# A change to a kernel

A Trainium2 kernel in raw Bass. Each change is traced through the code before it is run; then its result is given, and at the end why.

## The inputs

From the reference program:

~~~python
D_MODEL = 1024
BATCH = 1
SEQ = 512
DEPTH = 1
GLA_HEADS = 4
GLA_DK = 128
GLA_DV = 256
GLA_GATE_RANK = 16
GLA_GATE_NORM = 16.0
GLA_CHUNK = 64
SWA_HEADS = 16
SWA_KV_HEADS = 4
SWA_HEAD_DIM = 64
SWA_WINDOW = 128
SWA_BLOCK = 128
ROPE_THETA = 500000.0
ROPE_DIM = SWA_HEAD_DIM // 4
PEER_HEADS = 8
PEER_NKEYS = 128
PEER_EXPERTS = PEER_NKEYS * PEER_NKEYS
PEER_QDIM = 256
PEER_TOPK = 16
PEER_TOKEN_BLOCK = 128
NORM_EPS = 1e-6
GLA_KW = GLA_HEADS * GLA_DK
GLA_VW = GLA_HEADS * GLA_DV
SWA_QW = SWA_HEADS * SWA_HEAD_DIM
SWA_KVW = SWA_KV_HEADS * SWA_HEAD_DIM
IN_SPLITS = (GLA_KW, GLA_KW, GLA_VW, GLA_VW, GLA_GATE_RANK, SWA_QW, SWA_KVW, SWA_KVW, D_MODEL, D_MODEL)
IN_WIDTH = sum(IN_SPLITS)
IN_SPLIT_POINTS = tuple(int(v) for v in np.cumsum(IN_SPLITS)[:-1])
N_HEADS_A = 8
HEAD_DIM_A = 64
ROPE_DIM_A = HEAD_DIM_A // 4
NOPE_DIM_A = HEAD_DIM_A - ROPE_DIM_A
KV_RANK = 128
IDX_HEADS = 8
IDX_DIM = 32
IDX_ROPE_DIM = IDX_DIM // 4
TOPK_MAX = 256
N_HEADS_B = 8
def setup_inputs(seed=0):
    out = dict(first_inputs(seed))
    for name, value in second_inputs(seed + 1).items():
        if name != "x":
            out[name + "_2"] = value
    return out
def setup_inputs(seed=0):
    import zlib
    import numpy as np
    out = dict(_drawn_inputs(seed))
    spreads = {}
    factors = {'norm_mix_g': 3.385,
     'b_gk': 3.519,
     'gla_norm_g': 6.246,
     'q_norm_g': 8.0,
     'k_norm_g': 8.0,
     'attn_sinks': 64.0,
     'norm_ffn_g': 8.0,
     'w_peer_q': 3.375,
     'peer_sub_keys': 3.372,
     'peer_u': 3.667,
     'peer_v': 3.343,
     'g_mix_2': 3.458,
     'g_kv_2': 28.946,
     'g_out_a_2': 64.0,
     'g_out_b_2': 64.0,
     'g_ffn_2': 37.198}
    for name, (base, spread) in spreads.items():
        noise = np.random.default_rng([zlib.crc32(name.encode()), seed]).standard_normal(out[name].shape)
        drawn = base * np.exp(spread * noise) if base else spread * noise
        out[name] = jnp.asarray(drawn.astype(out[name].dtype))
    for name, factor in factors.items():
        out[name] = (out[name] * factor).astype(out[name].dtype)
    return out
~~~

## The kernel

This version passes the check below. Parts that the changes do not touch are left out, as marked.

~~~python
from contextlib import ExitStack
import numpy as np
import concourse.bass as bass
from concourse import mybir
F32 = mybir.dt.float32
F32R = mybir.dt.float32r
F16 = mybir.dt.float16
I32 = mybir.dt.int32
U32 = mybir.dt.uint32
ALU = mybir.AluOpType
ACT = mybir.ActivationFunctionType
AX = mybir.AxisListType
T, D = 512, 1024
NB = T // 128
NC = D // 128
EPS = 1e-6
NEG = -1e30
GONE = -3e38
# ... lines 19 to 22 left out
UNIT = 2048
ND = T - 128
GATE = 2.0 ** 15
def const_table():
    p = np.arange(128)
    cols, at = [], {}
# ... lines 29 to 56 left out
        self.sem, self.points, self.n = sem, points, 0
    def up(self, *names, by=1):
        self.n += by
        for name in names:
            self.points[name] = (self.sem, self.n)
        return by
    def now(self):
        return self.sem, self.n
class Waits:
    def __init__(self, engine):
        self.engine, self.seen = engine, {}
    def wait_ge(self, sem, value):
        if value > self.seen.get(id(sem), 0):
            self.engine.wait_ge(sem, value)
            self.seen[id(sem)] = value
# ... lines 72 to 76 left out
def build(nc, inp, out, at, gbuf, hbuf, xbuf, mod_d):
    with ExitStack() as ctx:
        ncst = sum(n for _, n in at.values())
        cst = ctx.enter_context(nc.sbuf_tensor("cst", [128, ncst], F32))
        Xt = ctx.enter_context(nc.sbuf_tensor("xres", [128, NB * D], F32))
        Hh = ctx.enter_context(nc.sbuf_tensor("ht_hi", [128, NC * T], F32R))
        Hl = ctx.enter_context(nc.sbuf_tensor("ht_lo", [128, NC * T], F32R))
        ring = ctx.enter_context(nc.sbuf_tensor("ring", [128, R * UNIT], F32))
        parts = ctx.enter_context(nc.sbuf_tensor("parts", [128, 2 * 2 * UNIT], F32R))
        SCR = 26632
# ... lines 87 to 92 stand in the diff
        def steps(name):
            if name not in all_steps:
                all_steps[name] = Steps(ctx.enter_context(nc.semaphore(name)), points)
            return all_steps[name]
        def at_point(*name):
            return points[name] if counted else points.get(name, (None, 0))
        counted = False
        P, A, V, G = steps("pe_done"), steps("act_done"), steps("dve_done"), steps("pool_done")
        dm_x = [steps(f"x_landed{b}") for b in range(NB)]
        dm_cst = steps("constants_landed")
        dm_slot = [steps(f"unit_landed{i}") for i in range(R)]
        dm_h = [steps(f"h_kept{i}") for i in range(2)]
        dm_g = [steps(f"g_stored{i}") for i in range(2)]
        dm_gl = [steps(f"g_landed{i}") for i in range(3)]
        dm_hl = [steps(f"h_landed{i}") for i in range(2)]
        dm_mw = [steps(f"ada_landed{i}") for i in range(2)]
        dm_rows = [steps(f"rows_landed{i}") for i in range(5)]
        dm_xs = [steps(f"x_stored{b}") for b in range(NB)]
        dm_out = [steps(f"out_stored{b}") for b in range(NB)]
        def c(name):
            o, n = at[name]
            return cst[:, o:o + n]
        def at_(o, n):
            assert o + n <= SCR
            return scr[:, o:o + n]
# ... lines 118 to 120 left out
        def bc(ap, shape):
            return ap.broadcast_to(shape)
        def row(name):
            return inp[name] if len(inp[name].shape) == 1 else inp[name].rearrange("o d -> (o d)")
        X = Xt[:, :].rearrange("p (b d) -> p b d", b=NB)
# ... lines 126 to 128 left out
        one = c("one")
        bank_of, user, held, turn = {}, {}, set(), [0]
        def psum(key):
            b = bank_of.get(key, 0)
            return PSt[:, b * 512:(b + 1) * 512]
# ... lines 134 to 188 left out
        before = dict(zip(split_units[2:], split_units))
# ... lines 190 to 216 left out
        def cview(v, n):
            return v[:, 0:NC * n].rearrange("p (c n) -> p c n", c=NC)
# ... lines 219 to 222 left out
        def matmuls(e, ps, pairs, *names):
            n = len(pairs)
            for i, (l, r) in enumerate(pairs):
                ins = e.matmul(ps, l, r, start=(i == 0), stop=(i == n - 1))
# ... lines 227 to 240 left out
        def transposes(e, w, key, srcs, *names):
            ps = bank(w, key)
            for j, src in enumerate(srcs):
                ins = e.transpose(ps[:, j * 128:(j + 1) * 128], src, ident)
            ins.then_inc(P.sem, P.up(("ps", key), *names))
# ... lines 246 to 272 left out
        class Norm:
# ... lines 274 to 303 left out
            def dve(self, e, w):
                w.wait_ge(*at_point(*self.ready))
                w.wait_ge(*at_point("rstd", self.tag))
                for b in range(NB):
# ... lines 308 to 312 left out
                    ins = e.scalar_tensor_tensor(out=h, in0=X[:, b, :], scalar=self.ss[:, b:b + 1], in1=self.gain,
                                                 op0=ALU.mult, op1=ALU.mult)
                    if self.shift is not None:
                        ins.then_inc(V.sem, V.up())
                        w.wait_ge(*V.now())
                        ins = e.tensor_tensor(h, h, self.shift, ALU.add)
# ... lines 319 to 328 left out
        def sp_load_x(e, w):
            for b in range(NB):
                e.dma_start(X[:, b, :], inp["x"][0, b * 128:(b + 1) * 128, :]).then_inc(
                    dm_x[b].sem, dm_x[b].up(("x", b), by=16))
        def sp_row(e, name, dst, src):
            s = steps(name)
            e.dma_start(dst, src.partition_broadcast(128)).then_inc(s.sem, s.up((name,), by=16))
        def sp_small(e, name, dst, src):
            s = steps(name)
            e.dma_start(dst, src).then_inc(s.sem, s.up((name,), by=16))
# ... lines 339 to 341 left out
        QT, KT, BT, A1, A2, A3, A4 = [heads(2048 * i) for i in range(7)]
# ... lines 343 to 350 left out
        gn = at_(24720, 256)
# ... lines 352 to 406 stand in the diff
                V.sem, V.up(("free", key), ("mod_done", part)))
        def ada_turn(e, w):
            for part in range(2):
                w.wait_ge(*at_point("mod_done", part))
            ps = bank(w, ("modt",))
            e.transpose(ps[0:48, 0:128], md, ident).then_inc(P.sem, P.up(("ps", ("modt",))))
        U = number
        def gla_sp(e, w):
            w.wait_ge(*at_point("turned", "n1", NB - 1))
            w.wait_ge(*at_point("ht", "n1"))
            s = steps("gla_small_landed")
            e.dma_start(WK[0:16, :], flat2("w_gk2")).then_inc(s.sem, s.up(by=16))
            e.dma_start(WK[16:17, :], inp["b_gk"]).then_inc(s.sem, s.up(("gla_gate_weights",), by=16))
            sp_row(e, "gla_norm_gain", gn, row("gla_norm_g"))
            sp_small(e, "ada_bias", bd, inp["b_ada_2"])
            ada_load(e, w, 0)
# ... lines 423 to 436 stand in the diff
        def gla_pe(e, w):
# ... lines 438 to 440 left out
            for name in ("gq", "gk"):
                for s in range(2):
                    m = U[name, s]
# ... lines 444 to 450 stand in the diff
                    w.wait_ge(*at_point("gla_gate_weights"))
# ... lines 452 to 454 left out
            for s in range(4):
                m = U["gv", s]
# ... lines 457 to 475 stand in the diff
                transposes(e, w, ("ket", blk), [A4[:, j, blk * 128:(blk + 1) * 128] for j in range(4)])
            for blk in range(NB):
                ps = bank(w, ("att", blk))
                for h in range(4):
                    names = [("ps", ("att", blk))] if h == 3 else []
                    tk = slice(blk * 128, (blk + 1) * 128)
# ... lines 482 to 486 left out
            for blk in range(NB):
# ... lines 488 to 492 left out
                for half in range(2):
                    lo = half * 64
                    for h in range(4):
                        if (blk, half) != (0, 0):
                            w.wait_ge(*at_point("state", 2 * blk + half - 1, h))
                        e.matmul(PSt[lo:lo + 64, h * 512:h * 512 + 256], QT[:, h, blk * 128 + lo:blk * 128 + lo + 64],
                                 st[:, h, :], start=False, stop=True, skip_group_check=True).then_inc(
                                     P.sem, P.up(("ps", ("o", blk, h))))
                        take_bank(w, 4 + h, ("s", blk, half, h))
                        e.matmul(PSt[:, (4 + h) * 512:(4 + h) * 512 + 256], KE[lo:lo + 64, blk, h * 128:(h + 1) * 128],
                                 VV[lo:lo + 64, blk, h * 256:(h + 1) * 256], start=True, stop=True).then_inc(
                                     P.sem, P.up(("ps", ("s", blk, half, h)), ("scan_pe",)))
        AT = LA
        def gla_act(e, w):
            split_hi(e, w, U["gl", 0] + 1)
            for name, dst in (("gq", QT), ("gk", KT)):
# ... lines 509 to 511 left out
                if name == "gq":
                    for blk in range(NB):
# ... lines 514 to 523 stand in the diff
                    put_act(e, w, ("gv", s, blk), VV[:, blk, s * 256:(s + 1) * 256], psum(("gv", s, blk))[:, 0:256])
# ... lines 525 to 527 left out
            e.activation(A2, A1, ACT.Exp, scale=-1.0).then_inc(A.sem, A.up(("e2",)))
            w.wait_ge(*A.now())
            e.activation(A1, A1, ACT.Exp).then_inc(A.sem, A.up(("e1",)))
# ... lines 531 to 537 stand in the diff
                    put_act(e, w, ("gr", s, blk), X[:, blk, s * 256:(s + 1) * 256], psum(("gr", s, blk))[:, 0:256],
# ... lines 539 to 553 left out
        def gla_dve(e, w):
# ... lines 555 to 558 left out
            for name, dst in (("gq", QT), ("gk", KT)):
# ... lines 560 to 562 left out
                if name == "gq":
                    for blk in range(NB):
                        w.wait_ge(*at_point("la_log", blk))
# ... lines 566 to 578 left out
            e.tensor_tensor(ch(A1), ch(BT), bref, ALU.subtract).then_inc(V.sem, V.up(("b_ref",)))
# ... lines 580 to 584 left out
            e.scalar_tensor_tensor(out=A1, in0=QT, scalar=qscale, in1=A1, op0=ALU.mult, op1=ALU.mult).then_inc(V.sem, V.up())
            w.wait_ge(*V.now())
            w.wait_ge(*at_point("e3"))
# ... lines 588 to 597 stand in the diff
            for blk in range(NB):
                w.wait_ge(*at_point("ps", ("att", blk)))
                e.copy_predicated(AT[:, blk, :].rearrange("p (h t) -> p h t", h=4),
                                  bc(c("cmask").bitcast(I32).unsqueeze(1), [128, 4, 128]),
# ... lines 602 to 627 left out
                e.tensor_tensor(OA[:, blk, :], OA[:, blk, :], X[:, blk, :], ALU.mult).then_inc(V.sem, V.up(("oa",)))
# ... lines 629 to 635 left out
        ssq, ssk, gq, gk, snk, mrow1, nrow1, den1, es1 = [
# ... lines 637 to 648 left out
        def sliding_sp(e, w):
            w.wait_ge(*at_point("scan_pe"))
            w.wait_ge(*at_point("root", "gla"))
            s = steps("swa_small_landed")
# ... lines 653 to 660 stand in the diff
            if part < 2:
                m = U["ga", s]
                v = unit(w, m)
                cols_major(e, w, ("ga", s, j), v, j * 128, *([("used", m)] if j else []))
            else:
                m = U["wa", s]
# ... lines 667 to 673 left out
        def branch_act(e, w, f):
            s, part = f // 4, f % 4
# ... lines 676 to 679 left out
            if part < 2:
                if s:
                    w.wait_ge(*at_point("ma", s - 1, part))
                put_act(e, w, ("ga", s, part), SG[:, part, :], psum(("ga", s, part)), ("ga", s, part), func=ACT.Sigmoid)
        def branch_dve(e, w, f):
            s, part = f // 4, f % 4
            j = part % 2
            if part == 0:
                split_lo(e, w, U["ga", s] + 1)
# ... lines 689 to 694 stand in the diff
                    V.sem, V.up(("free", ("wa", s, j)), ("ma", s, j)))
# ... lines 696 to 704 left out
        def turn_a_pe(e, w):
            w.wait_ge(*at_point("oa"))
# ... lines 707 to 714 left out
        def sliding_pe(e, w):
            for s in range(6):
                m = U["sqkv", s]
# ... lines 718 to 720 left out
                if s == 0:
# ... lines 722 to 727 stand in the diff
            w.wait_ge(*at_point("kt2", 0))
            w.wait_ge(*at_point("kt2", 1))
            for n in range(NB):
                SSv, PT, L, k0 = span1(n)
                for g in range(6):
                    if g < 4:
                        for par in range(2):
                            ps = bank(w, ("lg", n, g, par))
                            for m in range(2):
                                h = 4 * g + par + 2 * m
                                names = [("ps", ("lg", n, g, par))] if m else []
                                matmuls(e, ps[:, m * L:(m + 1) * L],
# ... lines 740 to 745 stand in the diff
                            transposes(e, w, ("tp", n, g - 2, kt),
                                       [SSv[:, 4 * (g - 2) + j, kt * 128:(kt + 1) * 128] for j in range(4)], ("pt_pe", n))
                w.wait_ge(*at_point("pt", n))
                for g in range(4):
                    ps = bank(w, ("pv", n, g))
                    for par in range(2):
                        for kt in range(L // 128):
                            ins = e.matmul(
# ... lines 754 to 757 left out
                    ins.then_inc(P.sem, P.up(("ps", ("pv", n, g)), ("pv_pe", n)))
# ... lines 759 to 824 left out
        def sliding_dve(e, w):
# ... lines 826 to 846 left out
            for n in range(NB):
                SSv, PT, L, k0 = span1(n)
                for g in range(6):
                    if g < 4:
# ... lines 851 to 864 left out
                        w.wait_ge(*V.now())
# ... lines 866 to 871 stand in the diff
                        e.tensor_tensor(den1[:, hs], den1[:, hs], es1[:, hs], ALU.add).then_inc(V.sem, V.up())
# ... lines 873 to 875 left out
                        e.tensor_tensor(SSv[:, hs, :], SSv[:, hs, :], bc(den1[:, hs].unsqueeze(2), [128, 4, L]),
# ... lines 877 to 880 left out
        GT = at_(0, 4096).rearrange("p (c t) -> p c t", c=NC)
        OBh, OBl = [parts_at(6144 + 4096 * k, 4096).rearrange("p (c t) -> p c t", c=NC) for k in range(2)]
# ... lines 883 to 909 stand in the diff
                v = unit(w, m)
                for j in range(2):
                    ps = bank(w, ("wb", s, j))
# ... lines 913 to 926 stand in the diff
            w.wait_ge(*A.now())
            for k in range(4):
                cs = slice(2 * k, 2 * k + 2)
                e.activation(OBh[:, cs, :], OBT[:, cs, :], ACT.Copy).then_inc(A.sem, A.up(("ob_high", k)))
            for s in range(4):
                split_hi(e, w, U["gb", s] + 1)
# ... lines 933 to 988 left out
        def peer_order():
# ... lines 990 to 1013 left out
            chosen = False
            for tb in range(NB):
# ... lines 1016 to 1019 left out
                chosen = True
# ... lines 1021 to 1033 left out
        class Peer:
# ... lines 1035 to 1142 left out
            def fetch(self, e, w, g):
# ... lines 1144 to 1150 left out
                e.dma_start(self.GB[g % 3].rearrange("p b j t -> p (b j t)"), gbuf[g].rearrange("p b n -> p (b n)")).then_inc(
                    s.sem, s.up((self.tag, "g_landed", g), by=16))
# ... lines 1153 to 1157 left out
                e.dma_start(self.HB[g % 2].rearrange("p j t -> p (j t)"), hbuf[g]).then_inc(
                    s.sem, s.up((self.tag, "h_landed", g), by=16))
            def pe(self, e, w):
                tag, nq = self.tag, self.nq
                self.norm.pe(e, w)
                w.wait_ge(*at_point("ht", self.norm.tag))
                for s in range(nq // 2):
                    m = U[tag + "q", s]
# ... lines 1166 to 1174 stand in the diff
                if nq == 16:
                    mk = U["p1k", 0]
# ... lines 1177 to 1179 left out
                n = nq // 4
# ... lines 1181 to 1221 left out
            def down_pe(self, e, w):
                tag = self.tag
                for u in range(NU):
# ... lines 1225 to 1229 left out
                    for blk in range(1, NB):
                        for s in range(2):
# ... lines 1232 to 1237 left out
                            for k, (l, r) in enumerate(pairs):
                                ins = e.matmul(PSt[:, b * 512:(b + 1) * 512], l, r, start=(u == 0 and k == 0),
                                               stop=(u == NU - 1 and k == 5), skip_group_check=True)
                            if u == NU - 1:
                                ins.then_inc(P.sem, P.up(("ps", (tag, "y", b)), ("used", m)))
                            elif b == 7:
                                ins.then_inc(P.sem, P.up(("used", m), (tag, "down", u)))
            def act(self, e, w):
                tag, nq = self.tag, self.nq
                self.norm.act_root(e, w)
                self.norm.act(e, w)
                for s in range(nq // 2):
# ... lines 1250 to 1256 stand in the diff
                for tb in range(NB):
# ... lines 1258 to 1260 left out
                e.activation(self.iota_a, bc(c("iota")[:, 0:16].unsqueeze(2), [128, 16, 16]), ACT.Copy)
                e.activation(self.iota16, c("iota"), ACT.Copy).then_inc(
                    A.sem, A.up((tag, "iota4")))
                for kind, a, b, _ in order:
                    if kind == "up":
                        self.up_act(e, w, a, b)
                    if kind == "pick" and b == 15:
                        w.wait_ge(*self.pt("less_max", a))
                        GA = self.GA
                        e.activation(GA, GA, ACT.Exp).then_inc(A.sem, A.up((tag, "gate_exp", a)))
                    if kind == "turn" and a:
# ... lines 1272 to 1274 left out
                        for r in range(2):
                            src = psum(key)[:, 128 * r:128 * r + 128].rearrange("p (g t) -> p g t", t=8).unsqueeze(3)
                            e.activation(self.RT[:, gs, r, :, :], bc(src, [128, 16, 8, 2]), ACT.Copy).then_inc(
# ... lines 1278 to 1293 left out
            def spread_act(self, e, w, i):
                u = i // 4
                for g in range(2):
# ... lines 1297 to 1301 left out
                    e.activation(self.GS[u % 2][:, :, t0:t0 + 4].rearrange("p i t -> p t i"),
                                 psum(key).rearrange("p (t i) -> p t i", t=4), ACT.Copy, scale=1.0 / GATE).then_inc(
# ... lines 1304 to 1317 left out
            def dve(self, e, w):
                tag, nq = self.tag, self.nq
                self.norm.dve_root(e, w)
                self.norm.dve(e, w)
                for s in range(nq // 2):
# ... lines 1323 to 1330 stand in the diff
                    if kind == "up":
# ... lines 1332 to 1408 left out
            def places(self, e, w):
                P0, A0, A1, S1 = self.PD
# ... lines 1411 to 1432 left out
            def top16(self, e, w, i, n, src, work, vals, idx):
                w.wait_ge(*V.now())
                for g in range(n):
                    if i == 0:
                        ins = e.max(vals[:, g, 0:8], src[:, g, :])
                    if i == 1:
                        ins = e.max_index(idx[:, g, 0:8], vals[:, g, 0:8], src[:, g, :])
                    if i == 2:
                        ins = e.match_replace(work[:, g, :], vals[:, g, 0:8], src[:, g, :], GONE)
                    if i == 3:
                        ins = e.max(vals[:, g, 8:16], work[:, g, :])
                    if i == 4:
                        ins = e.max_index(idx[:, g, 8:16], vals[:, g, 8:16], work[:, g, :])
# ... lines 1446 to 1461 left out
            def add_row(self, e, w, k):
# ... lines 1463 to 1471 left out
                if k == 0 and self.gate is not None:
                    ins = e.tensor_scalar(x0, vr, wk, None, ALU.mult)
                else:
                    ins = e.scalar_tensor_tensor(out=x0, in0=vr, scalar=wk, in1=x0, op0=ALU.mult, op1=ALU.add)
# ... lines 1476 to 1534 left out
            def weigh_low(self, e, w, u):
                for j in range(2):
                    hv = self.HB[u // 2 % 2][:, (2 * u + j) % 4, :]
                    w.wait_ge(*self.pt("w_high", u, j))
                    e.tensor_tensor(self.Wp[u % 4][:, 1, j, :], hv, self.Wp[u % 4][:, 0, j, :].bitcast(F32),
# ... lines 1540 to 1555 stand in the diff
                for kind, a, b, _ in order:
# ... lines 1557 to 1570 left out
                if self.gate is not None:
                    for b in range(2, 8):
                        xv = X[:, b // 2, (b % 2) * 512:(b % 2) * 512 + 512]
                        w.wait_ge(*self.pt("yg", b))
                        e.tensor_tensor(xv, xv, at_(1024 + 512 * b, 512), ALU.add).then_inc(G.sem, G.up((tag, "x", b // 2)))
            def gather(self, e, w, name, table, rows, k):
                s = dm_rows[k % len(rows)]
                e.indirect_dma_start(rows[k % len(rows)], None, table,
                                     bass.IndirectOffsetOnAxis(ap=self.EID[:, k:k + 1], axis=0)).then_inc(
                                         s.sem, s.up((self.tag, name, k), by=16))
# ... lines 1581 to 1585 left out
        def sp_store_x(e, w):
            for b in range(NB):
                w.wait_ge(*at_point("p1", "x", b))
                e.dma_start(xbuf[b], X[:, b, :]).then_inc(dm_xs[b].sem, dm_xs[b].up(("x_stored", b), by=16))
# ... lines 1590 to 1600 left out
        WUK = at_(15360, 512).rearrange("p (j r) -> p j r", j=4)
# ... lines 1602 to 1610 stand in the diff
        AM = [None, at_(23552, 256), at_(23808, 384), at_(24192, 512)]
        QX = [Xt[:, 512 * h:512 * h + 512] for h in range(8)]
# ... lines 1613 to 1666 left out
        def mixers_pe(e, w):
# ... lines 1668 to 1702 left out
            for sb in range(NB):
                ins = e.matmul(ps[:, sb * 128:512], LF[:, sb, :], c("uo")[:, 0:512 - sb * 128],
                               start=(sb == 0), stop=(sb == NB - 1), skip_group_check=True)
            ins.then_inc(P.sem, P.up(("ps", "cum")))
# ... lines 1707 to 1770 left out
        def mixers_act(e, w):
# ... lines 1772 to 1810 left out
            for n in range(1, NB):
                L = 128 * (n + 1)
                for h in range(8):
# ... lines 1814 to 1817 left out
                    e.activation(RL[h % 2][:, 0:L], psum(k)[:, 0:L], ACT.Relu, scale=32.0 ** -0.5).then_inc(
# ... lines 1819 to 1831 left out
            for s in range(2):
                split_hi(e, w, U["qkvb", 4 + s] + 1)
# ... lines 1834 to 1840 stand in the diff
                    latent_act(e, w, i + 1)
# ... lines 1842 to 1846 left out
                if 0 <= i - 1 < COUNT:
# ... lines 1848 to 1853 stand in the diff
                if i < COUNT:
# ... lines 1855 to 1857 left out
                    for hh in range(4):
                        ins = e.activation(SS[:, hh, :], SS[:, hh, :], ACT.Exp, bias=nrow[r][:, hh:hh + 1],
                                           accum_out=den[r][:, hh:hh + 1])
                    ins.then_inc(A.sem, A.up(("exp2", i)))
# ... lines 1862 to 1901 left out
        def mixers_dve(e, w):
# ... lines 1903 to 1942 left out
            e.tensor_tensor(FZ, M2[:, :, 440:448], bc(fb.unsqueeze(1), [128, NB, 8]), ALU.add).then_inc(
# ... lines 1944 to 1952 left out
            for n in range(1, NB):
                L = 128 * (n + 1)
                tok = slice(n * 128, n * 128 + 128)
                for h in range(8):
                    w.wait_ge(*at_point("relu", n, h))
                    wt = IWS[:, n, h:h + 1]
                    if h == 0:
                        e.tensor_scalar(SCO[n], RL[0][:, 0:L], wt, None, ALU.mult).then_inc(V.sem, V.up(("summed", n, h)))
                    else:
                        w.wait_ge(*V.now())
                        e.scalar_tensor_tensor(out=SCO[n], in0=RL[h % 2][:, 0:L], scalar=wt, in1=SCO[n],
                                               op0=ALU.mult, op1=ALU.add).then_inc(V.sem, V.up(("summed", n, h)))
                w.wait_ge(*V.now())
# ... lines 1966 to 1972 stand in the diff
                    weights_dve(e, w, i)
                if 0 <= i - 1 < COUNT:
# ... lines 1975 to 1982 stand in the diff
                L = 128 * (n + 1)
                src = SCO[n] if k % 16 == 0 else SCW[:, 0:L]
                w.wait_ge(*V.now())
                e.max(m8, src).then_inc(V.sem, V.up())
                w.wait_ge(*V.now())
# ... lines 1988 to 1994 stand in the diff
            if i == 0:
# ... lines 1996 to 2182 left out
            peer2.dve(e, w)
            final_dve(e, w)
# ... lines 2185 to 2190 stand in the diff
        for program in (pe_program, act_program, dve_program, pool_program, sp_program):
            program(Counting())
# ... lines 2193 to 2214 left out
def _arrays(inputs):
# ... lines 2216 to 2224 left out
    sent["peer_sub_keys"] = np.ascontiguousarray(a["peer_sub_keys"][0].reshape(16, 128, 128).transpose(2, 0, 1))
    sent["peer_u"] = up_rows(a["peer_u"][0])
    sent["p1_rows_u"] = a["peer_u"][0]
# ... lines 2228 to 2234 stand in the diff
    sent["peer_keys1_2"] = np.ascontiguousarray(a["peer_keys1_2"][0].T)
    sent["peer_keys2_2"] = np.ascontiguousarray(a["peer_keys2_2"][0].T)
# ... lines 2237 to 2244 left out
def make(nc, sent, at):
    inp = {k: nc.dram_tensor(f"in_{k}", v.shape, mybir.dt.from_np(v.dtype), kind="ExternalInput").ap()
# ... lines 2247 to 2261 left out
~~~

## The check

Each version is built for the chip and then run in the instruction-level simulator with its race detector on. The run must end, and the outputs must be finite and agree with the reference within bounds. A version can fail by a data race, a semaphore race, a deadlock, NaN or inf, wrong values, a read of memory that it has not written, or a refusal by the build. The simulator fills memory that was never written with NaN and refuses most reads of bytes that still belong to an earlier tile.

## Change 1, to the kernel above

~~~diff
--- before.py
+++ after.py
@@ -87,6 +87,7 @@
         with nc.sbuf_tensor("scr_parts", [128, SCR], F32R) as scr_r:
             pass
         scr = ctx.enter_context(nc.sbuf_tensor("scr", [128, SCR], F32))
+        mod_t = ctx.enter_context(nc.sbuf_tensor("mod_t", [128, 96], F32))
         PSt = ctx.enter_context(nc.psum_tensor("ps", [128, 8 * 512], F32))
         points = {}
         all_steps = {}
@@ -352,55 +353,66 @@
         OAT = at_(22016, 4096).rearrange("p (c t) -> p c t", c=NC)
         def ch(x):
             return x.rearrange("p h (n k) -> p (h n) k", k=64)
-        ADA = 24
-        ADA_PARTS = [(0, 9), (9, ADA)]
-        ada_in = [[Xt[:, 2048 * k:2048 * k + 2048] for k in range(2)], [at_(22016 + 2048 * k, 2048) for k in range(2)]]
-        ada_acc = [[at_(o + 256 * k, 256) for k in range(4)] for o in (24976, 15360)]
-        md, bd = at_(26112, 48), at_(26160, 48)
-        mrows = at_(26208, 128)
+        ADA, ADA_2, ADA_HALF = 30, 10, 18
         ct = at_(26624, 8)
-        def ada_part(s):
-            return int(s >= ADA_PARTS[1][0])
+        md, bd = mod_t[:, 0:48], mod_t[:, 48:96]
+        mrows = at_(15360, 128)
+        def ada_cols(s):
+            return range(2 * s, 2 * s + 2) if s < ADA_HALF else range(s + ADA_HALF, s + ADA_HALF + 1)
+        def ada_in(s):
+            if s < ADA_2:
+                return Xt[:, 2048 * (s % 2):2048 * (s % 2) + 2048]
+            if s < ADA_HALF:
+                return Xt[:, 2048 * ((s + 1) % 2):2048 * ((s + 1) % 2) + 2048]
+            return Xt[:, 2048 + 1024 * (s % 2):3072 + 1024 * (s % 2)]
+        def ada_acc(s):
+            if s < ADA_2:
+                return at_(24976 + 256 * (s % 4), 256)
+            if s < ADA_HALF:
+                return at_(26112 + 256 * (s % 2), 256)
+            return at_(26112 + 128 * ((s - ADA_HALF) % 4), 128)
         def ada_load(e, w, s):
-            a = ADA_PARTS[ada_part(s)][0]
-            k = (s - a) % 2
-            if s - a >= 2:
+            if ADA_2 <= s < ADA_2 + 2:
+                w.wait_ge(*at_point("oa"))
+            elif s in (ADA_HALF, ADA_HALF + 1):
+                w.wait_ge(*at_point("ada_sum", ADA_HALF - 2))
+            elif s >= 2:
                 w.wait_ge(*at_point("ada_sum", s - 2))
-            e.dma_start(ada_in[ada_part(s)][k], inp["w_ada_2"][s]).then_inc(dm_mw[k].sem, dm_mw[k].up(("ada", s), by=16))
+            cols = ada_cols(s)
+            e.dma_start(ada_in(s).rearrange("p (h n) -> p h n", n=1024),
+                        inp["w_ada_2"][cols[0]:cols[-1] + 1].rearrange("h p n -> p h n")).then_inc(
+                            dm_mw[s % 2].sem, dm_mw[s % 2].up(("ada", s), by=16))
         def ada_pool(e, w, s):
-            part = ada_part(s)
-            a = ADA_PARTS[part][0]
-            x = ada_in[part][(s - a) % 2]
+            x = ada_in(s).rearrange("p (h n) -> p h n", n=1024)
+            h = len(ada_cols(s))
             w.wait_ge(*at_point("c_act"))
             w.wait_ge(*at_point("ada", s))
-            e.tensor_tensor(cview(x, 256), cview(x, 256), bc(ct.unsqueeze(2), [128, NC, 256]), ALU.mult).then_inc(G.sem, G.up())
-            for n in (1024, 512):
+            v = x.rearrange("p h (c n) -> p h c n", c=NC)
+            e.tensor_tensor(v, v, bc(ct.unsqueeze(1).unsqueeze(3), [128, h, NC, 128]), ALU.mult).then_inc(G.sem, G.up())
+            for n in (512, 256):
                 w.wait_ge(*G.now())
-                e.tensor_tensor(x[:, 0:n], x[:, 0:n], x[:, n:2 * n], ALU.add).then_inc(G.sem, G.up())
+                e.tensor_tensor(x[:, :, 0:n], x[:, :, 0:n], x[:, :, n:2 * n], ALU.add).then_inc(G.sem, G.up())
             w.wait_ge(*G.now())
-            if s - a >= 4:
-                w.wait_ge(*at_point("ada_read", s - 4))
-            e.tensor_tensor(ada_acc[part][(s - a) % 4], x[:, 0:256], x[:, 256:512], ALU.add).then_inc(
-                G.sem, G.up(("ada_sum", s)))
+            read = {10: None, 11: None, 18: 16, 19: 16, 20: 17, 21: 17}.get(s, s - (4 if s < 10 or s > 21 else 2))
+            if read is not None and read >= 0:
+                w.wait_ge(*at_point("ada_read", read))
+            e.tensor_tensor(ada_acc(s).rearrange("p (h n) -> p h n", n=128), x[:, :, 0:128], x[:, :, 128:256],
+                            ALU.add).then_inc(G.sem, G.up(("ada_sum", s)))
         def ada_pe(e, w, s):
-            part = ada_part(s)
-            a, b = ADA_PARTS[part]
-            key = ("mods", part)
-            if s == a:
+            key = ("mods", int(s >= ADA_2))
+            if s in (0, ADA_2):
                 bank(w, key)
                 held.add(bank_of[key])
             w.wait_ge(*at_point("ada_sum", s))
-            acc = ada_acc[part][(s - a) % 4]
-            e.matmul(psum(key)[:, 2 * s:2 * s + 1], acc[:, 0:128], one, start=True, stop=True)
-            names = [("ps", key)] if s == b - 1 else []
-            e.matmul(psum(key)[:, 2 * s + 1:2 * s + 2], acc[:, 128:256], one, start=True, stop=True).then_inc(
-                P.sem, P.up(("ada_read", s), *names))
-            if s == b - 1:
+            for j, n in enumerate(ada_cols(s)):
+                ins = e.matmul(psum(key)[:, n:n + 1], ada_acc(s)[:, 128 * j:128 * j + 128], one, start=True, stop=True)
+            last = s in (ADA_2 - 1, ADA - 1)
+            ins.then_inc(P.sem, P.up(("ada_read", s), *([("ps", key)] if last else [])))
+            if last:
                 held.discard(bank_of[key])
         def ada_dve(e, w, part):
-            a, b = ADA_PARTS[part]
             key = ("mods", part)
-            cols = slice(2 * a, 2 * b)
+            cols = slice(2 * ADA_2, 48) if part else slice(0, 2 * ADA_2)
             w.wait_ge(*at_point("ps", key))
             w.wait_ge(*at_point("ada_bias"))
             e.tensor_tensor(md[:, cols], psum(key)[:, cols], bd[:, cols], ALU.add).then_inc(
@@ -423,14 +435,14 @@
             ada_load(e, w, 1)
             for m in range(U["gl", 0], U["sqkv", 0]):
                 load(e, w, m + R + 1)
-                if U["gq", 0] <= m < U["gv", 3]:
+                if U["gq", 0] <= m <= U["gv", 3]:
                     ada_load(e, w, 2 + m - U["gq", 0])
         def gla_pool(e, w):
             w.wait_ge(*at_point("turned", "n1", NB - 1))
             w.wait_ge(*at_point("ht", "n1"))
             e.memset(GL[0:17, :], 1.0).then_inc(G.sem, G.up(("gl_ones",)))
             e.memset(st, 0.0).then_inc(G.sem, G.up(("state_zero",)))
-            for s in range(*ADA_PARTS[0]):
+            for s in range(ADA_2):
                 ada_pool(e, w, s)
             w.wait_ge(*at_point("bt_done"))
             e.memset(LA, 0.0).then_inc(G.sem, G.up(("att_zero",)))
@@ -444,7 +456,7 @@
                     v = unit(w, m)
                     cols_major(e, w, (name, s, 0), v, 0)
                     cols_major(e, w, (name, s, 1), v, 128, ("used", m))
-                    for i in {("gq", 1): (0, 1), ("gk", 0): (2,), ("gk", 1): (3,)}.get((name, s), ()):
+                    for i in {("gk", 0): (0, 1, 2), ("gk", 1): (3,)}.get((name, s), ()):
                         ada_pe(e, w, i)
                 if name == "gq":
                     w.wait_ge(*at_point("gl_copied"))
@@ -457,19 +469,19 @@
                 v = unit(w, m)
                 for blk in range(NB):
                     rows_major(e, w, ("gv", s, blk), v, 256, blk, *([("used", m)] if blk == NB - 1 else []))
-                for i in ((4,), (5,), (6,), (7,))[s]:
-                    ada_pe(e, w, i)
+                ada_pe(e, w, 4 + s)
             w.wait_ge(*at_point("la", NB - 1))
             for h in range(4):
                 ps = bank(w, ("bt", h))
                 for blk in range(NB):
                     names = [("ps", ("bt", h)), ("bt_done",)] if blk == NB - 1 else []
                     matmuls(e, ps[:, blk * 128:(blk + 1) * 128], [(LA[:, blk, h * 128:(h + 1) * 128], c("u64"))], *names)
-            ada_pe(e, w, 8)
             for s in range(4):
                 m = U["gr", s]
                 v = unit(w, m)
                 for blk in range(NB):
+                    if (s, blk) in ((0, 1), (0, 2)):
+                        ada_pe(e, w, 7 + blk)
                     rows_major(e, w, ("gr", s, blk), v, 256, blk, *([("used", m)] if blk == NB - 1 else []))
             w.wait_ge(*at_point("k_end"))
             for blk in range(NB):
@@ -514,10 +526,11 @@
                         t1 = A1[:, blk, :]
                         w.wait_ge(*at_point("ps", ("la", blk)))
                         e.activation(t1, psum(("la", blk)), ACT.Abs).then_inc(A.sem, A.up())
-                        w.wait_ge(*A.now())
-                        e.activation(t1, t1, ACT.Exp, scale=-1.0).then_inc(A.sem, A.up())
-                        w.wait_ge(*A.now())
-                        e.activation(t1, t1, ACT.Ln, bias=one).then_inc(A.sem, A.up(("la_log", blk)))
+                    w.wait_ge(*A.now())
+                    e.activation(A1, A1, ACT.Exp, scale=-1.0).then_inc(A.sem, A.up())
+                    w.wait_ge(*A.now())
+                    for blk in range(NB):
+                        e.activation(A1[:, blk, :], A1[:, blk, :], ACT.Ln, bias=one).then_inc(A.sem, A.up(("la_log", blk)))
             for s in range(4):
                 split_hi(e, w, U["gv", s] + 1)
                 for blk in (0, 2):
@@ -531,7 +544,7 @@
             e.activation(A3, BT, ACT.Exp).then_inc(A.sem, A.up(("e3",)))
             w.wait_ge(*at_point("b_last"))
             e.activation(A4, A4, ACT.Exp).then_inc(A.sem, A.up(("e4",)))
-            w.wait_ge(*at_point("ada_sum", ADA_PARTS[0][1] - 1))
+            w.wait_ge(*at_point("ada_sum", ADA_2 - 1))
             for s in range(4):
                 split_hi(e, w, U["gr", s] + 1)
                 for blk in range(NB):
@@ -588,10 +601,9 @@
             e.scalar_tensor_tensor(out=QT, in0=QT, scalar=qscale, in1=A3, op0=ALU.mult, op1=ALU.mult).then_inc(V.sem, V.up())
             w.wait_ge(*at_point("e4"))
             e.tensor_tensor(A4, KT, A4, ALU.mult).then_inc(V.sem, V.up(("k_end",)))
+            ada_dve(e, w, 0)
             for s in range(4):
                 split_lo(e, w, U["gr", s] + 1)
-                if s == 0:
-                    ada_dve(e, w, 0)
             for blk in (1, 3):
                 put_dve(e, w, ("ket", blk), KE[:, blk, :], psum(("ket", blk)), ("ket", blk))
             w.wait_ge(*at_point("att_zero"))
@@ -653,8 +665,18 @@
             e.dma_start(gq, row("q_norm_g").partition_broadcast(128)).then_inc(s.sem, s.up(by=16))
             e.dma_start(gk, row("k_norm_g").partition_broadcast(128)).then_inc(s.sem, s.up(by=16))
             e.dma_start(snk, row("attn_sinks").partition_broadcast(128)).then_inc(s.sem, s.up(("swa_small",), by=16))
+            ada_load(e, w, 10)
+            ada_load(e, w, 11)
+            behind = {U["ga", 0]: (22, 23), U["wa", 0]: range(24, 30)}
+            for s in range(6):
+                behind[U["sqkv", s]] = (12 + s,) if s < 5 else range(17, 22)
             for m in range(U["sqkv", 0], U["gb", 0]):
                 load(e, w, m + R + 1)
+                for s in behind.get(m, ()):
+                    ada_load(e, w, s)
+        def sliding_pool(e, w):
+            for s in range(ADA_2, ADA):
+                ada_pool(e, w, s)
         def branch_pe(e, w, f):
             s, part = f // 4, f % 4
             j = part % 2
@@ -689,6 +711,7 @@
             if part == 2:
                 split_lo(e, w, U["wa", s] + 1)
             if part >= 2:
+                w.wait_ge(*at_point("ada_sum", ADA - 1 if s >= 2 else ADA_HALF - 1))
                 w.wait_ge(*at_point("ps", ("wa", s, j)))
                 w.wait_ge(*at_point("ga", s, j))
                 e.tensor_tensor(MA[:, 2 * s + j, :], psum(("wa", s, j)), SG[:, j, :], ALU.mult).then_inc(
@@ -722,6 +745,8 @@
                     turn_a_pe(e, w)
                 if s >= 2:
                     turn_q_pe(e, w, s - 2)
+                for i in ((), (10,), (11, 12), (13,), (14,), (15,))[s]:
+                    ada_pe(e, w, i)
             w.wait_ge(*at_point("k_doubled"))
             for blk in range(NB):
                 transposes(e, w, ("tk", blk), [KD[:, blk, j * 128:(j + 1) * 128] for j in range(4)])
@@ -740,6 +765,9 @@
                                         [(QT2[par * 64:par * 64 + 64, h // 2, n * 128:(n + 1) * 128],
                                           KT2[par * 64:par * 64 + 64, h // 4, k0:k0 + L])], *names)
                         branch_pe(e, w, 4 * n + g)
+                    for i in {(0, 1): (16,), (0, 4): (17,), (1, 0): (18, 19), (1, 1): (20, 21), (1, 2): (22, 23), (1, 3): (24,),
+                              (1, 4): (25,), (1, 5): (26, 27), (2, 1): (28, 29)}.get((n, g), ()):
+                        ada_pe(e, w, i)
                     if g > 1:
                         w.wait_ge(*at_point("weights", n, g - 2))
                         for kt in range(L // 128):
@@ -866,6 +894,8 @@
                         e.tensor_tensor(es1[:, hs], snk[:, hs], mrow1[:, hs], ALU.subtract)
                         e.tensor_scalar(nrow1[:, hs], mrow1[:, hs], -1.0, None, ALU.mult).then_inc(V.sem, V.up(("neg", n, g)))
                         branch_dve(e, w, 4 * n + g)
+                        if (n, g) == (2, 2):
+                            ada_dve(e, w, 1)
                     if 0 < g <= 4:
                         hs = slice(4 * g - 4, 4 * g)
                         w.wait_ge(*at_point("exp", n, g - 1))
@@ -883,27 +913,20 @@
         def sp_join(e, w):
             w.wait_ge(*at_point("pv_pe", NB - 1))
             sp_row(e, "ffn_gain", at_(14336, D), row("norm_ffn_g"))
-            ada_load(e, w, 9)
-            ada_load(e, w, 10)
             for m in range(U["gb", 0], U["wo", 0]):
                 load(e, w, m + R + 1)
-                ada_load(e, w, 11 + m - U["gb", 0])
             w.wait_ge(*at_point("merged"))
             for b in range(NB):
                 e.dma_start(X[:, b, :], inp["x"][0, b * 128:(b + 1) * 128, :]).then_inc(
                     dm_x[b].sem, dm_x[b].up(("x2", b), by=16))
             for m in range(U["wo", 0], U["p1q", 0]):
                 load(e, w, m + R + 1)
-                ada_load(e, w, 11 + m - U["gb", 0])
-            ada_load(e, w, 23)
         def join_pe(e, w):
             for s in range(4):
                 m = U["gb", s]
                 v = unit(w, m)
                 cols_major(e, w, ("gb", s, 0), v, 0)
                 cols_major(e, w, ("gb", s, 1), v, 128, ("used", m))
-                for i in ((), (9, 10), (11,), (12,))[s]:
-                    ada_pe(e, w, i)
             w.wait_ge(*at_point("ob_low"))
             for s in range(4):
                 m = U["wb", s]
@@ -913,14 +936,12 @@
                     matmuls(e, ps, [x for cc in range(NC) for x in three(
                         v[0][:, cc, j * 128:(j + 1) * 128], v[1][:, cc, j * 128:(j + 1) * 128],
                         OBh[:, cc, :], OBl[:, cc, :])], ("ps", ("wb", s, j)), *([("used", m)] if j else []))
-                ada_pe(e, w, 13 + s)
             w.wait_ge(*at_point("merged"))
             for s in range(4):
                 m = U["wo", s]
                 v = unit(w, m)
                 for blk in range(NB):
                     rows_major(e, w, ("wo", s, blk), v, 256, blk, *([("used", m)] if blk == NB - 1 else []))
-                ada_pe(e, w, 17 + s)
         def join_act(e, w):
             w.wait_ge(*at_point("pv_pe", NB - 1))
             w.wait_ge(*at_point("swa", "dve"))
@@ -1166,9 +1187,7 @@
                     v = unit(w, m)
                     cols_major(e, w, (tag, "qp", 2 * s), v, 0)
                     cols_major(e, w, (tag, "qp", 2 * s + 1), v, 128, ("used", m))
-                    if nq == 16 and s < 3:
-                        ada_pe(e, w, 21 + s)
-                    if nq == 16 and s == 6:
+                    if nq == 16 and s == 5:
                         ada_turn(e, w)
                 w.wait_ge(*self.pt("qp_out", 0))
                 w.wait_ge(*self.pt("qp_out", 1))
@@ -1250,7 +1269,7 @@
                     split_hi(e, w, U[tag + "q", s] + 1)
                     put_act(e, w, (tag, "qp", 2 * s), self.QP[:, :, 2 * s, :],
                             psum((tag, "qp", 2 * s)).rearrange("p (b t) -> p b t", b=NB), (tag, "qp_out", 0))
-                    if nq == 16 and s == 7:
+                    if nq == 16 and s == 6:
                         put_act(e, w, ("modt",), mrows[0:48, :], psum(("modt",))[0:48, 0:128], ("mod_rows",))
                 if nq == 16:
                     split_hi(e, w, U["p1k", 0] + 1)
@@ -1323,8 +1342,6 @@
                     split_lo(e, w, U[tag + "q", s] + 1)
                     put_dve(e, w, (tag, "qp", 2 * s + 1), self.QP[:, :, 2 * s + 1, :],
                             psum((tag, "qp", 2 * s + 1)).rearrange("p (b t) -> p b t", b=NB), (tag, "qp_out", 1))
-                    if nq == 16 and s == 2:
-                        ada_dve(e, w, 1)
                 if nq == 16:
                     split_lo(e, w, U["p1k", 0] + 1)
                 for kind, a, b, _ in order:
@@ -1540,16 +1557,9 @@
                                     ALU.subtract).then_inc(V.sem, V.up((self.tag, "weighed", u)))
             def pool(self, e, w):
                 tag = self.tag
-                if self.nq == 16:
-                    for s in range(9, 22):
-                        ada_pool(e, w, s)
                 w.wait_ge(*at_point("row", self.norm.tag, 0))
                 w.wait_ge(*self.pt("x_saved"))
                 e.tensor_copy(X[:, 0, :], self.norm.hb[0]).then_inc(G.sem, G.up(("row_kept", self.norm.tag)))
-                if self.nq == 16:
-                    for s in range(22, ADA):
-                        ada_pool(e, w, s)
-                    w.wait_ge(*at_point("mod"))
                 if self.nq == 8:
                     w.wait_ge(*at_point("ht", self.norm.tag))
                     e.memset(self.kd, 0.0).then_inc(G.sem, G.up((tag, "keys_zero")))
@@ -1602,9 +1612,9 @@
         WUV = at_(15872, 512)
         MIX = at_(16384, 4096).rearrange("p (b n) -> p b n", b=NB)
         VB = MIX[:, :, 512:1024]
-        SCO = [None, at_(4096, 256), at_(4352, 384), at_(4736, 512)]
-        SCW = at_(5248, 512)
-        RL = [at_(5760, 512), at_(6272, 512)]
+        SCO = [None, at_(4096, 256), at_(4352, 384), at_(5120, 512)]
+        SCW = at_(5632, 512)
+        RL = [at_(6144, 512), at_(7296, 512)]
         LF = at_(6784, 512).rearrange("p (b n) -> p b n", b=NB)
         QL = [at_(20480 + 512 * k, 512).rearrange("p (h t) -> p h t", h=4) for k in range(2)]
         IKZ = at_(21504, 2048).rearrange("p (r t) -> p r t", r=4)
@@ -1834,7 +1844,7 @@
                 for blk in range(NB):
                     put_act(e, w, ("vb", s, blk), VB[:, blk, 256 * s:256 * s + 256], psum(("vb", s, blk))[:, 0:256])
             put_act(e, w, "cum", CUM, psum("cum"), ("cum",))
-            w.wait_ge(*at_point("chosen"))
+            w.wait_ge(*at_point("chosen", 2))
             latent_act(e, w, 0)
             for i in range(COUNT + 3):
                 if i + 1 < COUNT and turns[i + 1][0]:
@@ -1848,6 +1858,8 @@
                     _, n, g, L, SS, PT = span2(i - 1)
                     if i >= 3:
                         w.wait_ge(*at_point("ps", ("av", i - 3)))
+                    if n >= 2:
+                        w.wait_ge(*at_point("chosen", 3))
                     for kt in range(n + 1):
                         k = ("wt", i - 1, kt)
                         put_act(e, w, k, PT[:, kt, :, :], psum(k).rearrange("p (h q) -> p h q", h=4), ("pt2", i - 1))
@@ -1966,7 +1978,7 @@
                 e.tensor_tensor(SCO[n][:, tok], SCO[n][:, tok], c("causal")[:, 384:512], ALU.add).then_inc(V.sem, V.up())
             for s in range(6):
                 split_lo(e, w, U["qkvb", s] + 1)
-                best_dve(e, w, 8 * s, 8 * s + 8)
+                best_dve(e, w, 7 * s, 7 * s + 7)
             w.wait_ge(*at_point("cum"))
             for i in range(COUNT + 3):
                 if i < COUNT:
@@ -1975,8 +1987,11 @@
                     divided_dve(e, w, i - 1)
                 if i < COUNT:
                     exponents_dve(e, w, i)
+                if i < 4:
+                    best_dve(e, w, *SOUGHT[i])
                 if i < 8:
                     decay_dve(e, w, i)
+        SOUGHT = [(42, 44), (44, 46), (46, 47), (47, 48)]
         def best_dve(e, w, k0, k1):
             for k in range(k0, k1):
                 n = 1 + k // 16
@@ -1988,7 +2003,7 @@
                 e.match_replace(SCW[:, 0:L], m8, src, GONE).then_inc(V.sem, V.up())
                 if k % 16 == 15:
                     w.wait_ge(*V.now())
-                    e.tensor_scalar(AM[n], SCW[:, 0:L], -2e38, NEG, ALU.is_gt, ALU.mult).then_inc(V.sem, V.up(("chosen",)))
+                    e.tensor_scalar(AM[n], SCW[:, 0:L], -2e38, NEG, ALU.is_gt, ALU.mult).then_inc(V.sem, V.up(("chosen", n)))
         def weights_dve(e, w, i):
             sparse, n, g, L, SS, PT = span2(i)
             mask = (AM[n] if n else c("causal")[:, 384:512]) if sparse else c("causal")[:, 512 - L:512]
@@ -2185,6 +2200,7 @@
         def pool_program(e):
             w = Waits(e)
             gla_pool(e, w)
+            sliding_pool(e, w)
             peer1.pool(e, w)
             mixers_pool(e, w)
             peer2.pool(e, w)
@@ -2228,7 +2244,7 @@
     sent["w_in_2"] = a["w_in_2"][0]
     sent["c_2"] = np.ascontiguousarray(a["c_2"].reshape(NC, 128).T)
     sent["w_ada_2"] = np.ascontiguousarray(
-        a["w_ada_2"][0].reshape(NC, 128, 24, 256).transpose(2, 1, 0, 3)).reshape(24, 128, UNIT)
+        a["w_ada_2"][0].reshape(NC, 128, 48, 128).transpose(2, 1, 0, 3)).reshape(48, 128, 1024)
     sent["b_ada_2"] = np.ascontiguousarray(a["b_ada_2"][0].reshape(48, 128).T)
     sent["positions_2"] = np.ascontiguousarray(a["positions_2"].reshape(NB, 128).T)
     sent["w_uk_2"] = np.ascontiguousarray(a["w_uk_2"][0].transpose(1, 2, 0))
~~~

### Trace

1. Hunks in order.
 - `mod_t` [128, 96]: a new 384-byte tensor.
 - ada helpers: 24 slices become 30. Slices 0..17 carry two 128-wide columns and 18..29 carry one. Inputs lie in Xt, accumulators at 24976 or 26112, `mrows` at 15360, `md`/`bd` in `mod_t`; semaphores are `dm_mw[s % 2]`.
 - GLA: SP loads 2..9, Pool sums 0..9, PE reads moved, ACT Exp batched over A1, `ada_dve(0)` moved ahead of the gr splits.
 - Sliding: SP issues loads 10..29, with a new `sliding_pool`, PE reads of 10..29, new `ada_sum` waits in `branch_dve`, and `ada_dve(1)` at (2,2).
 - Join and peer: the ada calls and the Pool wait on "mod" are removed; the turn moves to s 5 and 6.
 - Mixers: SCO[3], SCW and RL move; the top-k search is spread; "chosen" carries n.
 - Host: `w_ada_2` is reshaped to 48 x 128 x 1024.

2. Space. `mod_t` adds 384 bytes per partition. `R` and `ncst` stand in left-out lines, so no total can be formed.

3. Columns and layout. `ada_cols`: s=0 gives 0,1; s=9 gives 18,19; s=10 gives 20,21; s=17 gives 34,35; s=18 gives 36; s=29 gives 47. That is all 48 columns once. The host row is (c, n) with 8 x 128 = 1024. Pool folds 1024 to 512, 256 and 128 along c, with `w.wait_ge(*G.now())` between folds. Each PSUM column gets one `start=True, stop=True` matmul, so clearing bank bits harms nothing. `ada_dve` takes 0:20, then 20:48, which matches.

4. Accumulators. s=10 and 11 use 26112..26624, ending where `ct` begins. s=12..17 wait `ada_read` s-2. s=18,19 split the 256 words of slice 16 and wait read 16; s=20,21 split those of 17 and wait read 17; s=22 waits read 18. Each overwrite has its reader ordered. Whether sliding keeps small tensors there is in left-out lines.

5. Inputs. s=10 uses Xt[2048:4096], s=11 Xt[0:2048], after "oa". s=16 uses the upper half and s=17 the lower. s=18 uses 2048:3072 and s=19 3072:4096, both out of slice 16's half, and both wait `ada_sum` of ADA_HALF-2 = 16. So no bytes collide: `branch_dve` holds its MA writes behind sums 17 and 29.

6. Batched ACT. Four Abs, `A.now()`, one Exp over A1, `A.now()`, four Ln. Both read-after-writes are waited. The four la banks stay live together, and the mods bank is now taken only at gk 0, after la. No cycle appears.

7. GLA order. Could `ada_dve(0)` ahead of `split_lo` block PE? It needs the read of slice 9, which PE does between gr blocks of s=0. Unit gr 0 is split by the gv 3 step, `split_lo(U["gv", 3] + 1)` in kind, so PE reaches it. SP issues 9 at gv 3 and sum 9 needs read 5, done in gv 1. No loop.

8. Sliding deadlock. DVE at (0,2) waits sum 17, which needs read 15 (PE at sqkv 5) and load 17, which needs sum 15. SP then stalls at load 20 for sum 18, which needs read 16 at PE (0,1); that is reachable with the units already loaded. Load 22 needs sum 20, read 17 at (0,4). Load 28 needs sum 26, read 22 at (1,2). DVE at (2,2) waits sum 29, read 25 at (1,4). All precede their consumers.

9. Semaphore counts. The load of slice s increments `dm_mw[s % 2]` by 16, and Pool waits `at_point("ada", s)`. dm_mw[1] carries 1, 3, 5, ..., so slice 17 is its ninth load (value 144) and slice 19 its tenth (160). Can 19 be issued while 17 is in flight? In the ordinary branch `elif s >= 2` waits `ada_sum` s-2, which proves the previous load on that semaphore landed. Slices 10 and 11 wait "oa": ACT writes gr into X only after sum 9, so 8 and 9 have landed.

10. The exception is `elif s in (ADA_HALF, ADA_HALF + 1)`: both wait sum 16. For 18 that is the previous load on dm_mw[0]. For 19 the previous one on dm_mw[1] is 17, and sum 16 says nothing about it, since Pool sums 16 before it waits for 17. SP issues them together: `behind[U["sqkv", 5]]` is `range(17, 22)`, so 17, 18 and 19 follow with only the waits on sums 15 and 16 between. No printed SP wait mentions ("ada", 17) or sum 17 first.

11. Consequence. Pool's wait for dm_mw[1] >= 144 can be met by part of 17's increments plus part of 19's. The Trainium skill's page on DMA states that two DMAs in flight sharing one semaphore let an early wait pass before the first has fully landed, and that completion is not FIFO per issuing engine. Issuing both from SP therefore does not close it. The bytes of 17 (Xt[0:2048]) could then be read before landing.

12. Do other shared semaphores look alike? `gla_small_landed` and `swa_small_landed` are waited at the total after the last load, so nothing partial counts. Loads 20 and 21 wait sums 18 and 19, and 22..29 wait s-2. Only the pair 17 and 19 overlaps.

13. Remaining places. `ada_dve(1)` at DVE (2,2) frees the mods bank; whether PE could take it just before depends on the left-out allocator. At (2,2) PE takes two lg banks and one wa bank before DVE needs it. `mrows` at 15360 without the Pool wait on "mod", and the moved SCO, SCW and RL, depend on hidden layouts. Best steps 0..41 and then 42..47 cover all 48, and ACT waits `chosen` 3 before PT of n >= 2.

14. Weighing. The overlap of loads 17 and 19 on dm_mw[1] is unordered on the printed lines, whatever the timing, and the earlier code kept one load in flight per semaphore. The expected first failure is a semaphore race at Pool's wait for slice 17; a stale read of Xt would only follow from it.

Verdict before the run: it fails with a semaphore race (chance of passing: 10 in 100).

### Result

The version failed with a semaphore race.

~~~text
SemaphoreRace: Pool (I-30721) waits for semaphore $121 ada_landed1 >= 144, which can be met by SP (I-144) (incremented it to 144) and also by SP (I-147) (incremented it to 160): on hardware the wait may pass after either.
~~~

## Trying a fix

Step 10 found this: Pool's wait for `ada_landed1` >= 144 counts slice 17, and SP's increment to 160 is slice 19, issued after sum 16 only. Slice 19 must wait for sum 17. Dropping the special branch gives that and leaves slice 18 on sum 16.

~~~diff
--- before.py
+++ after.py
@@ -375,6 +375,4 @@
             if ADA_2 <= s < ADA_2 + 2:
                 w.wait_ge(*at_point("oa"))
-            elif s in (ADA_HALF, ADA_HALF + 1):
-                w.wait_ge(*at_point("ada_sum", ADA_HALF - 2))
             elif s >= 2:
                 w.wait_ge(*at_point("ada_sum", s - 2))
~~~

Sum 17 follows Pool's wait for 144, so slice 19's increments come after that wait. No deadlock is added: SP issues slice 20 directly after 19, and that load already waits for sum 18, which Pool reaches only after sum 17. The bytes of 19 stay free, since sum 17 follows sum 16. What remains is a second fault hidden in the moved `mrows`, accumulators or `SCO`, whose neighbours stand in left-out lines. Chance of passing: 77 in 100.

The patched version passed the check.

The check found no second fault behind the race; the patched version was not run on a chip. The patch cures it: SP issues slice 19 only after sum 17, hence after the wait that 19's increments could have met. It gives up the overlap of load 19 with load 17 and its sum. A semaphore of its own for slice 19 would also keep its increments out of that wait. The forecast's doubt about `mrows`, the accumulators and `SCO` rested on left-out neighbours and did not come true.

## Why change 1 failed

The rule, stated by the Trainium skill's DMA page, is that loads in flight together must not share a semaphore where a wait counts only the earlier of them: early engine completions of a later DMA can fill the count of an earlier one. Before the change, each slice beyond the first two of a part waited for `ada_sum` of s - 2, which proved that the previous load on its semaphore had landed.

The failing version was not run on a chip; there the wait could pass early, and Pool could read stale bytes where part of slice 17 had not landed.

The trace in hindsight. The verdict was right. Step 10 decided it, by testing the exceptional branch against each semaphore's previous load; step 9 had already given the two counts that the message repeats. The result settles which shared semaphore fails first. Since the patched version passed, the check raised no objection to the doubts left in step 13. Steps 4, 6, 7 and 13 lean partly on left-out lines (sliding buffers, bank allocator, unit order, hidden layouts), and step 5's closing claim leans on the unprinted place of `MA`.

To carry over. When a change regroups DMA loads or gives some of them a different wait, find for each load the previous one on its semaphore and the printed wait that proves that one landed, unless every wait on that semaphore counts both loads; disjoint destination bytes do not supply it.
